# A change to a kernel

A Trainium2 kernel in raw Bass. Each change is traced through the code before it is run; then its result is given, and at the end why.

## The inputs

From the reference program:

~~~python
D_MODEL = 1024
BATCH = 1
SEQ = 512
DEPTH = 1
N_HEADS = 8
N_KV = 2
GQ = N_HEADS // N_KV
HD = 64
Q_WIDTH = N_HEADS * HD
KV_WIDTH = N_KV * HD
WINDOW = 128
BLK = 128
N_FGROUPS = 4
FG_DIM = 128
F_WIDTH = N_FGROUPS * FG_DIM
N_BUCKETS = 32
MAX_DIST = 128
D_FF = 2816
EPS = 1e-6
NEG = -1e30
IN_WIDTH = Q_WIDTH + 2 * KV_WIDTH + F_WIDTH + 2 * D_MODEL
kernel_name = "hybrid_window_gqa_fnet_gated_macaron"
_drawn_inputs = setup_inputs
def setup_inputs(seed: int = 0) -> dict:
    key = jax.random.key(seed)
    ks = jax.random.split(key, 20)
    f32 = jnp.float32
    def w(k, shape, fan_in):
        return jax.random.normal(k, shape, f32) * (fan_in ** -0.5)
    def gain(k, shape):
        return 1.0 + 0.02 * jax.random.normal(k, shape, f32)
    return {
        "x": jax.random.normal(ks[0], (BATCH, SEQ, D_MODEL), f32),
        "g_ffn1": gain(ks[1], (DEPTH, D_MODEL)),
        "w_up1": w(ks[2], (DEPTH, D_MODEL, 2 * D_FF), D_MODEL),
        "w_down1": w(ks[3], (DEPTH, D_FF, D_MODEL), D_FF),
        "g_mix": gain(ks[4], (DEPTH, D_MODEL)),
        "w_in": w(ks[5], (DEPTH, D_MODEL, IN_WIDTH), D_MODEL),
        "b_gate": 0.01 * jax.random.normal(ks[6], (DEPTH, 2 * D_MODEL), f32),
        "sink": 0.5 * jax.random.normal(ks[7], (DEPTH, N_HEADS), f32),
        "rel_bias": 0.5 * jax.random.normal(ks[8], (N_BUCKETS, N_HEADS), f32),
        "w_branch_a": w(ks[9], (DEPTH, Q_WIDTH, D_MODEL), Q_WIDTH),
        "w_branch_b": w(ks[10], (DEPTH, F_WIDTH, D_MODEL), F_WIDTH),
        "w_out": w(ks[11], (DEPTH, D_MODEL, D_MODEL), D_MODEL),
        "g_ffn2": gain(ks[12], (DEPTH, D_MODEL)),
        "w_up2": w(ks[13], (DEPTH, D_MODEL, 2 * D_FF), D_MODEL),
        "w_down2": w(ks[14], (DEPTH, D_FF, D_MODEL), D_FF),
        "g_final": gain(ks[15], (D_MODEL,)),
    }
def setup_inputs(seed=0):
    import zlib
    import numpy as np
    out = dict(_drawn_inputs(seed))
    spreads = {}
    factors = {'g_ffn1': 6.11,
     'g_mix': 7.208,
     'b_gate': 64.0,
     'sink': 8.0,
     'g_ffn2': 7.717,
     'g_final': 8.168}
    for name, (base, spread) in spreads.items():
        noise = np.random.default_rng([zlib.crc32(name.encode()), seed]).standard_normal(out[name].shape)
        drawn = base * np.exp(spread * noise) if base else spread * noise
        out[name] = __import__('jax').numpy.asarray(drawn.astype(out[name].dtype))
    for name, factor in factors.items():
        out[name] = (out[name] * factor).astype(out[name].dtype)
    return out
~~~

## The kernel

This version passes the check below. Parts that the changes do not touch are left out, as marked.

~~~python
from contextlib import ExitStack
import numpy as np
import concourse.bass as bass
from concourse import mybir
F32 = mybir.dt.float32
F32R = mybir.dt.float32r
ACT = mybir.ActivationFunctionType
ALU = mybir.AluOpType
P = 128
SEQ, D_MODEL, D_FF = 512, 1024, 2816
N_HEADS, N_KV, HD = 8, 2, 64
GQ = N_HEADS // N_KV
BLK = WINDOW = 128
N_BUCKETS, MAX_DIST = 32, 128
N_FGROUPS, FG_DIM = 4, 128
# ... lines 16 to 19 left out
TB = SEQ // P
# ... lines 21 to 40 left out
G_END = G_DOWN[1] + SLOTS * DK
# ... lines 42 to 51 left out
NORM_FFN1, NORM_MIX, NORM_FFN2, NORM_FINAL = range(4)
B_SUM, B_RSTD = [4, 0, 4, 4], [5, 1, 5]
B_F, B_POS, B_COS, B_SIN, B_VT = [4, 5, 6, 7], [4, 5], 6, 7, 3
B_S = 4
B_PT, B_O = [2, 6], 3
B_B = [0, 1, 7]
HALF = SEQ // 2
# ... lines 59 to 61 left out
HK = DK // 2
# ... lines 63 to 65 left out
NHALF = SEQ // 2
# ... lines 67 to 87 left out
def shape_constants():
    n, k = np.arange(NHALF)[:, None], np.arange(NHALF + 1)[None, :]
    turn = 2 * np.pi * ((n * k) % SEQ) / SEQ
    scale = 1.0 / np.sqrt(SEQ * FG_DIM)
# ... lines 92 to 169 left out
def build(nc, io):
# ... lines 171 to 178 left out
    with ExitStack() as ctx:
# ... lines 180 to 182 left out
        def place(name, shape, dt, offset=None):
            here = at[0] if offset is None else offset
            size = int(np.prod(shape[1:])) * 4
            t = nc.alloc_sbuf_tensor_at(name, shape, dt, offset=here)
            if offset is None:
                at[0] = here + (size + 31) // 32 * 32
            return t, here, (size + 31) // 32 * 32
        cos_t, _, _ = place("cos_t", [P, NHALF + 2], F32)
        consts, _, _ = place("consts", [P, ROWS], F32)
        warm, _, _ = place("warm", [P, 2], F32)
        sink, _, _ = place("sink", [P, N_HEADS], F32)
        half, _, _ = place("half", [P, TB], F32)
        var, _, _ = place("var", [P, TB], F32)
        rinv, _, _ = place("rinv", [P, TB], F32)
        mx, _, _ = place("mx", [P, 2, GQ], F32)
        negm, _, _ = place("negm", [P, 2, GQ], F32)
        sdiff, _, _ = place("sdiff", [P, 2, GQ], F32)
        psumr, _, _ = place("psumr", [P, 2, GQ], F32)
        esink, _, _ = place("esink", [P, 2, GQ], F32)
        den, _, _ = place("den", [P, 2, GQ], F32)
        rden, _, _ = place("rden", [P, 2, GQ], F32)
        at[0] = (at[0] + TILE_AT - 1) // TILE_AT * TILE_AT
        xT, _, _ = place("xT", [P, DK * SEQ], F32)
        h_hi, h_at, _ = place("h_hi", [P, DK * SEQ], F32R)
        h_lo, _, _ = place("h_lo", [P, DK * SEQ], F32R)
        t_sum, _, _ = place("t_sum", [P, 8, HK, HALF], F32, h_at)
        t_lo, _, _ = place("t_lo", [P, 7, HK, HALF], F32R, h_at)
        raw, _, _ = place("raw", [P, SLOTS, DK, P], F32)
        w_hi, _, _ = place("w_hi", [P, SLOTS, DK, P], F32R)
        w_lo, _, _ = place("w_lo", [P, SLOTS, DK, P], F32R)
        rstd, _, _ = place("rstd", [P, SEQ], F32)
        ssum, ssum_at, _ = place("ssum", [P, SEQ], F32)
        sq, _, _ = place("sq", [P, 2, SEQ], F32)
# ... lines 216 to 223 stand in the diff
        assert br_at + SEQ * 4 == ua_at + 3 * SEQ * 4
        gate_t, up_t = [ga_t, gb_t], [ua_t, ub_t]
        s_a, _, _ = place("s_a", [P, GQ, 3 * BLK], F32, ssum_at)
        s_b, _, _ = place("s_b", [P, GQ, 3 * BLK], F32, ua_at)
        s_t = [s_a, s_b]
        uv_t, _, _ = place("uv_t", [P, 3, SEQ], F32, ssum_at)
# ... lines 230 to 236 stand in the diff
        a_t, _, _ = place("a_t", [P, FK * SEQ], F32, al_at)
        hf_at = al_at + (FK - 2 * DK) * SEQ * 4
        assert FK - 2 * DK >= DIRECT
        hf_hi, _, _ = place("hf_hi", [P, DK * SEQ], F32R, hf_at)
        hf_lo, _, _ = place("hf_lo", [P, DK * SEQ], F32R, hf_at + DK * SEQ * 4)
        t_hi, _, t_size = place("t_hi", [P, 7, HK, HALF], F32R, act_at)
        raw_b, _, raw_size = place("raw_b", [P, SLOTS, DK, P], F32, act_at + t_size)
# ... lines 244 to 247 left out
        x_rows, _, xr_size = place("x_rows", [P, TB, D_MODEL], F32, act_at)
        gain_rows, gr_at, gr_size = place("gain_rows", [DK, P], F32, h_at)
        table_b, tb_at, tb_size = place("table_b", [N_BUCKETS, N_HEADS], F32, gr_at + gr_size)
        onehot, _, _ = place("onehot", [N_BUCKETS, NREL + 1], F32, tb_at + tb_size)
# ... lines 252 to 257 left out
        kp_hi, _ = reuse("kp_hi", [P, N_KV, SEQ], F32R)
        kp_lo, _ = reuse("kp_lo", [P, N_KV, SEQ], F32R)
        v_st, _ = reuse("v_st", [P, N_KV, TB, P], F32R)
# ... lines 261 to 263 left out
        qo_hi, _ = reuse("qo_hi", [P, GQ, SEQ], F32R)
        qo_lo, _ = reuse("qo_lo", [P, GQ, SEQ], F32R)
        fy_hi, _ = reuse("fy_hi", [P, N_FGROUPS, SEQ], F32R)
        fy_lo, _ = reuse("fy_lo", [P, N_FGROUPS, SEQ], F32R)
        tab_at = here[0]
        tab_hi, _ = reuse("tab_hi", [P, TABLE], F32R)
        tab_lo, _ = reuse("tab_lo", [P, TABLE], F32R)
        uv_lo, _ = reuse("uv_lo", [P, 2 * TP, SEQ], F32R)
        tab_raw, _, _ = place("tab_raw", [P, TABLE], F32, bias_at)
        pt_hi, pt_at, pt_size = place("pt_hi", [P, 2, GQ * BLK], F32R, uv_at)
        pt_lo, _, _ = place("pt_lo", [P, 2, GQ * BLK], F32R, uv_at + pt_size)
        mix_b, _, _ = place("mix_b", [P, DK * SEQ], F32, tab_at)
        m_hi, _, m_size = place("m_hi", [P, DK * SEQ], F32R, act_at)
        m_lo, _, _ = place("m_lo", [P, DK * SEQ], F32R, act_at + m_size)
        y_rows, _, _ = place("y_rows", [P, TB, D_MODEL], F32, h_at)
        banks = [ctx.enter_context(nc.psum_tensor(f"bank{i}", [P, SEQ], F32)) for i in range(8)]
        def sem(name):
            return ctx.enter_context(nc.semaphore(name))
# ... lines 282 to 289 left out
        ident_ready, fills_ready = sem("ident_ready"), sem("fills_ready")
        sum_added, rinv_ready = sem("sum_added"), sem("rinv_ready")
# ... lines 292 to 295 left out
        pt_hi_ready, o_hi_ready, eo_hi_ready = sem("pt_hi_ready"), sem("o_hi_ready"), sem("eo_hi_ready")
        f_copied, uv_hi_ready, edges_ready = sem("f_copied"), sem("uv_hi_ready"), sem("edges_ready")
        cos_copied, y_hi_ready, m_hi_ready = sem("cos_copied"), sem("y_hi_ready"), sem("m_hi_ready")
        last_squared, y_rows_ready, scaled_act = sem("last_squared"), sem("y_rows_ready"), sem("scaled_act")
# ... lines 300 to 306 stand in the diff
        pt_lo_ready, o_lo_ready, eo_lo_ready = sem("pt_lo_ready"), sem("o_lo_ready"), sem("eo_lo_ready")
        uv_formed, uv_lo_ready = sem("uv_formed"), sem("uv_lo_ready")
        y_ready, y_lo_ready = sem("y_ready"), sem("y_lo_ready")
        last_updated, last_scaled = sem("last_updated"), sem("last_scaled")
# ... lines 311 to 313 left out
        sum_done, rstd_done, v_turned = sem("sum_done"), sem("rstd_done"), sem("v_turned")
# ... lines 315 to 323 left out
        block = ctx.enter_context(nc.Block())
# ... lines 325 to 329 left out
        def h_of(n):
            return (h_hi, h_lo) if n == NORM_MIX else (hf_hi, hf_lo)
# ... lines 332 to 343 left out
        def half_rows(v):
            return slice(v * HD, (v + 1) * HD)
# ... lines 346 to 352 left out
        @block.sync
        def _(sp):
# ... lines 355 to 358 left out
            def up(r, it, j, n=0):
                g = G_UP[r] + j
                col = it * (2 * P) + (j // 2) * P + (j % 2) * D_FF
                cols = slice(col, col + P) if isinstance(it, int) else bass.ds(sp.snap(col), P)
# ... lines 363 to 454 left out
            for h in range(2):
                for c in range(2):
                    cols = slice(c * D_MODEL // 2, (c + 1) * D_MODEL // 2)
                    sp.wait_ge(scaled_dve, 2 * h + c + 1)
                    sp.dma_start(ov[:, 2 * h, cols], y_rows[:, 2 * h, cols]).then_inc(out_stored, 16)
            sp.wait_ge(out_stored, 16 * 2 * TB)
        @block.scalar
        def _(act):
            def copy(dst, src, scale=1.0):
                return nc.scalar.activation(dst, src, ACT.Copy, scale=scale)
            def split_hi(g, it=0, n=0):
# ... lines 466 to 475 left out
                at_a = g - G_A if not static or n == 0 else g + n * it - G_A
                if 0 <= at_a < 2 * DK and at_a % 2:
                    turn_ = at_a // SLOTS + (0 if static else it)
                    act.wait_ge(a_second[at_a % SLOTS // 2], 16 * turn_ + 16)
# ... lines 480 to 485 stand in the diff
            def residual(n, m, odd, first=False):
                if n < NORM_FINAL:
                    copy(tile(h_of(n)[0], m), tile(xT, m), scale=gain(n, m)).then_inc(h_hi_ready, 1)
                else:
                    copy(gate_t[odd][:, :], tile(xT, m), scale=gain(n, m)).then_inc(h_hi_ready, 1)
                square(tile(xT, m), odd, first)
            def square(src, odd, first):
                nc.scalar.activation(ssum[:, :] if first else sq[:, odd, :], src, ACT.Square).then_inc(sq_ready, 1)
            act.dma_start(gain_rows[:, :], io["g_ffn1"][0].rearrange("(r p) -> r p", p=P)).then_inc(gain_landed, 16)
            act.wait_ge(fills_ready, 1)
            nc.scalar.activation(warm[:, :], ones[:, 0:2], ACT.Silu)
            act.wait_ge(gain_ready, 1)
            def x_hi(m):
                act.wait_ge(turned, m + 1)
                copy(tile(hf_hi, m), banks[x_bank(m)][:, :], scale=gain(NORM_FFN1, m)).then_inc(h_hi_ready, 1)
            def x_square(m):
                act.wait_ge(x_ready, m + 1)
                square_free(NORM_FFN1, m)
# ... lines 504 to 510 left out
                    split_hi(piece[1])
            def direct_hi(r, j):
                split_hi(G_UP[r] + j)
            def silu(r, d):
# ... lines 515 to 522 stand in the diff
                if r == 0:
                    act.wait_ge(row_ready, 1)
                    act.dma_start(bias_rows, bias_row[:, :]).then_inc(bias_stored, 16)
                t_rounded(r, T_B11)
                direct_hi(r, 8)
                t_rounded(r, T_1)
                t_rounded(r, T_B21)
                direct_hi(r, 9)
# ... lines 531 to 533 left out
                direct_hi(r, 10)
# ... lines 535 to 537 left out
                direct_hi(r, 11)
# ... lines 539 to 543 left out
            def t_rounded(r, t):
# ... lines 545 to 547 left out
                copy(t_hi[:, t, :, :], t_sum[:, t, :, :]).then_inc(t_hi_ready, 1)
            def group_hi(r, q, group, it=0):
# ... lines 550 to 561 left out
                copy(w_hi[:, slot, 0:nk, :], pair_raw[q % 2][:, slot, 0:nk, :]).then_inc(w_hi_ready, 1)
            def first_product(r, q, it=0):
# ... lines 564 to 566 left out
                copy(p1_t[:, q % 2, :], banks[W_X[q % 2]][:, 0:HALF]).then_inc(p1_ready, 1)
            def silu_c11(r, q, it=0):
# ... lines 569 to 573 left out
                nc.scalar.activation(gate_t[q % 2][:, 0:HALF], banks[W_X[q % 2]][:, 0:HALF],
                                     ACT.Silu).then_inc(c11_read, 1)
            def silu_c12(r, q, it=0):
                act.wait_ge(c12_ready, PAIRS * r + q + 1 + 2 * it)
                nc.scalar.activation(gate_t[q % 2][:, HALF:SEQ], gate_t[q % 2][:, HALF:SEQ],
                                     ACT.Silu).then_inc(gates_ready, 1)
# ... lines 580 to 588 left out
            def a_rounded(r, c):
# ... lines 590 to 600 left out
                copy(a_hi[:, tiles], a_t[:, tiles]).then_inc(a_hi_ready, 1)
# ... lines 602 to 623 left out
            def turned_rows(m, odd):
                act.wait_ge(y_turned, m + 1)
                dst = y_rows[:, :, m * P:(m + 1) * P] if isinstance(m, int) else y_rows[:, :, bass.ds(m * P, P)]
                copy(dst, banks[6 + odd][:, :].rearrange("p (t d) -> p t d", t=TB)).then_inc(y_rows_ready, 1)
            def ffn_down(r, it, first=False, last=False, n=2 * SLOTS):
                for j in range(2):
                    g, m = G_DOWN[r] + SLOTS * j, 2 * it + j
                    ahead = not (r == 1 and last and j == 1)
# ... lines 632 to 638 left out
                    nrm = NORM_MIX if r == 0 else NORM_FINAL
# ... lines 640 to 644 left out
            for r in range(2):
# ... lines 646 to 656 left out
                ffn_down(r, DK // 2 - 1, last=True)
# ... lines 658 to 660 left out
                for step in mixer_schedule(MIXER_SCALAR):
                    kind = step[0]
                    if kind == "f":
                        grp = step[1]
                        if grp == N_FGROUPS - 1:
                            act.wait_ge(rinv_ready, NORM_MIX + 1)
                            for t in range(TP):
                                act.wait_ge(f_done, t + 1)
                                copy(gate_t[t][:, :], banks[B_F[t]][:, :], scale=rinv[:, t:t + 1]).then_inc(f_copied, 1)
                            for nth, i in enumerate((0, 2, 1, 3)):
# ... lines 671 to 676 stand in the diff
                    elif kind == "k":
                        act.wait_ge(out_read, O_K + 1)
                        for v in range(N_KV):
                            for to in range(2):
                                last = copy(kp_hi[half_rows(to), v, :], ga_t[half_rows(v), :])
                        last.then_inc(proj_hi_ready, 1)
# ... lines 683 to 690 left out
                    elif kind == "q_round":
                        c = step[1]
                        act.wait_ge(out_read, O_Q + c + 1)
                        for v in range(N_KV):
                            last = copy(q_of[v][half_rows(v), c, :], gate_t[(c + 1) % 2][half_rows(v), :])
                        last.then_inc(proj_hi_ready, 1)
                    elif kind == "turn_v":
                        act.wait_ge(v_turned, 1)
                        v_rows = banks[B_VT][:, :].rearrange("p (t d) -> p t d", t=TB)
                        for v in range(N_KV):
                            last = copy(v_st[:, v, :, half_rows(v)], v_rows[:, :, half_rows(v)])
                        last.then_inc(v_hi_ready, 1)
                    elif kind == "channels":
# ... lines 704 to 707 left out
                        copy(cos_t[:, :], banks[B_COS][:, 0:NHALF + 2]).then_inc(cos_copied, 1)
                        act.wait_ge(cos_copied, grp + 1)
                        copy(y_t[:, 0:NHALF + 1:NHALF], cos_t[:, P:2 * P + 1:P]).then_inc(edges_ready, 1)
                    elif kind == "y_round":
# ... lines 712 to 714 left out
                        copy(fy_hi[:, grp, :], y_t[:, :]).then_inc(y_hi_ready, 1)
                    elif kind == "positions":
                        grp = step[1]
                        act.wait_ge(pos_done, grp + 1)
                        copy(fy_hi[:, grp, :], banks[B_POS[grp % 2]][:, :]).then_inc(eo_hi_ready, 1)
# ... lines 720 to 728 left out
                    elif kind == "turn":
# ... lines 730 to 733 left out
                        copy(pt_hi[:, t % 2, :], banks[B_PT[t % 2]][:, :]).then_inc(pt_hi_ready, 1)
                    elif kind == "sum":
# ... lines 736 to 741 left out
                        copy(y_t[half_rows(kv), :], banks[B_O][half_rows(1 - kv), :]).then_inc(o_shifted, 1)
# ... lines 743 to 755 left out
                def mix(pair, n=SLOTS):
                    for i in range(2):
# ... lines 758 to 766 left out
                        copy(tile(m_hi, m), up_t[i][:, :]).then_inc(m_hi_ready, 1)
# ... lines 768 to 770 left out
                for m in range(DK):
                    act.wait_ge(out_read, O_OUT + m + 1)
                    copy(tile(hf_hi, m), tile(xT, m), scale=gain(NORM_FFN2, m)).then_inc(h_hi_ready, 1)
                    split_hi(G_OUT + m + SLOTS)
                    square_free(NORM_FFN2, m)
                    square(tile(xT, m), m % 2, m == 0)
            for h in range(2):
                cols, blocks = slice(h * HALF, (h + 1) * HALF), slice(2 * h, 2 * h + 2)
                square_free(NORM_FINAL, DK - 1)
# ... lines 780 to 783 left out
                copy(y_rows[:, blocks, (DK - 1) * P:DK * P],
                     banks[7][:, cols].rearrange("p (t d) -> p t d", t=2)).then_inc(y_rows_ready, 1)
                act.wait_ge(rinv_ready, NORM_FINAL + 1 + h)
                act.wait_ge(y_rows_ready, DK + h)
                t = 2 * h + 1
                for c in range(2):
                    half_cols = slice(c * D_MODEL // 2, (c + 1) * D_MODEL // 2)
                    part = y_rows[:, t, half_cols]
                    copy(part, part, scale=rinv[:, t:t + 1]).then_inc(scaled_act, 1)
                    act.wait_ge(scaled_act, 2 * h + c + 1)
                    act.dma_start(ov[:, t, half_cols], part).then_inc(out_stored, 16)
        @block.vector
        def _(dve):
            vec = nc.vector
            def split_lo(g, it=0, n=0):
# ... lines 799 to 801 left out
                vec.tensor_tensor(w_lo[:, s, 0:nk, :], raw[:, s, 0:nk, :], w_hi[:, s, 0:nk, :].bitcast(F32),
                                  ALU.subtract).then_inc(w_lo_ready, 1)
            def lo(dst, full, hi):
                return vec.tensor_tensor(dst, full, hi.bitcast(F32), ALU.subtract)
            def new_h_lo(n, m):
                dve.wait_ge(h_hi_ready, m + (DK * n + 1))
                hi_t, lo_t = h_of(n)
                vec.scalar_tensor_tensor(out=tile(lo_t, m), in0=tile(xT, m), scalar=gain(n, m),
                                         in1=tile(hi_t, m).bitcast(F32), op0=ALU.mult,
                                         op1=ALU.subtract).then_inc(h_lo_ready, 1)
            def norm_factors(n):
                mean(n)
                diagonal(n)
# ... lines 815 to 823 stand in the diff
                dve.wait_ge(rstd_ready, n + 1)
            def mean(n, blocks=(0, TB), nth=0):
                t0, t1 = blocks
                dve.wait_ge(sum_done, n + 1 + nth)
                vec.tensor_scalar(var[:, t0:t1], banks[B_SUM[n]][:, 2 * t0:2 * t1:2], 1.0 / D_MODEL, EPS, ALU.mult,
                                  ALU.add).then_inc(var_ready, 1)
# ... lines 830 to 832 left out
            for piece in X_ORDER:
                m = piece[1]
                if piece[0] == "h":
                    dve.wait_ge(h_hi_ready, m + 1)
                    vec.scalar_tensor_tensor(out=tile(hf_lo, m), in0=banks[x_bank(m)][:, :], scalar=gain(NORM_FFN1, m),
                                             in1=tile(hf_hi, m).bitcast(F32), op0=ALU.mult,
                                             op1=ALU.subtract).then_inc(h_lo_ready, 1)
# ... lines 840 to 845 left out
            def gate(r, d):
                dve.wait_ge(w_used, G_UP[r] + 2 * d + 1)
                vec.tensor_tensor(gate_t[d % 2][:, :], banks[(O_UP[r] + 2 * d) % BANKS][:, :], rstd[:, :],
                                  ALU.mult).then_inc(out_read, 1)
            def up(r, d):
                dve.wait_ge(w_used, G_UP[r] + 2 * d + 2)
                vec.tensor_tensor(up_t[d % 2][:, :], banks[(O_UP[r] + 2 * d + 1) % BANKS][:, :], rstd[:, :],
                                  ALU.mult).then_inc(out_read, 1)
            def swish(r, d):
                dve.wait_ge(out_read, O_UP[r] + 2 * d + 2)
                dve.wait_ge(silu_ready, DIRECT * r + d + 1)
                vec.tensor_tensor(tile(a_t, d), gate_t[d % 2][:, :], up_t[d % 2][:, :],
                                  ALU.mult).then_inc(product_ready, 1)
            def constants():
                dve.wait_ge(consts_turned, 1)
                vec.tensor_copy(consts[:, DK:ROWS], banks[6][:, 0:ROWS - DK]).then_inc(consts_ready, 1)
                dve.wait_ge(fills_ready, 3)
# ... lines 863 to 865 left out
            def direct_pairs(r):
                nrm = NORM_FFN1 if r == 0 else NORM_FFN2
# ... lines 868 to 914 left out
            def normed_h(n, m):
                left, right = (T_B11, T_B12) if m < HK else (T_B21, T_B22)
                dst = t_sum[:, left:right + 1:right - left, m % HK, :]
                vec.scalar_tensor_tensor(out=dst, in0=halves(tile(xT, m)), scalar=gain(n, m), in1=halves(rstd[:, :]),
                                         op0=ALU.mult, op1=ALU.mult).then_inc(normed, 1)
# ... lines 920 to 924 left out
            def sums(r, q, it=0):
# ... lines 926 to 929 left out
                vec.tensor_tensor(s13[:, HK:DK, :], a11, a21, ALU.subtract).then_inc(s13_ready, 1)
                vec.tensor_tensor(s13[:, 0:HK, :], a21, a22, ALU.add).then_inc(s13_ready, 1)
            def group_lo(r, q, group, it=0):
# ... lines 933 to 937 left out
                vec.tensor_tensor(w_lo[:, slot, 0:nk, :], pair_raw[q % 2][:, slot, 0:nk, :],
                                  w_hi[:, slot, 0:nk, :].bitcast(F32), ALU.subtract).then_inc(w_lo_ready, 1)
# ... lines 940 to 956 left out
            def swiglu(r, q, it=0):
# ... lines 958 to 960 left out
                vec.tensor_tensor(tile(a_t, DIRECT + q + 2 * it), gate_t[q % 2][:, :], up_t[q % 2][:, :],
                                  ALU.mult).then_inc(win_ready, 1)
# ... lines 963 to 1022 left out
            for r in range(2):
# ... lines 1024 to 1034 left out
                for step in mixer_schedule(MIXER_VECTOR):
# ... lines 1036 to 1061 left out
                    elif kind == "k_rest":
                        dve.wait_ge(proj_hi_ready, 1)
                        for v in range(N_KV):
                            for to in range(2):
                                last = lo(kp_lo[half_rows(to), v, :], ga_t[half_rows(v), :], kp_hi[half_rows(v), v, :])
# ... lines 1067 to 1080 left out
                    elif kind == "q_rest":
                        c = step[1]
                        dve.wait_ge(proj_hi_ready, 2 + c)
                        for v in range(N_KV):
                            last = lo(q_of[v][half_rows(1 - v), c, :], gate_t[(c + 1) % 2][half_rows(v), :],
                                      q_of[v][half_rows(v), c, :])
                        last.then_inc(proj_lo_ready, 1)
                    elif kind == "turn_v":
                        dve.wait_ge(v_hi_ready, 1)
                        v_rows = banks[B_VT][:, :].rearrange("p (t d) -> p t d", t=TB)
                        for v in range(N_KV):
                            last = lo(v_st[:, v, :, half_rows(1 - v)], v_rows[:, :, half_rows(v)],
                                      v_st[:, v, :, half_rows(v)])
                        last.then_inc(v_lo_ready, 1)
# ... lines 1095 to 1124 left out
                    elif kind == "max":
# ... lines 1126 to 1131 left out
                        vec.tensor_scalar(negm[:, b, :], mx[:, b, :], -1.0, None, ALU.mult).then_inc(max_ready, 1)
                        vec.tensor_tensor(sdiff[:, b, :], sk, mx[:, b, :], ALU.subtract).then_inc(max_ready, 1)
                    elif kind == "normalize":
# ... lines 1135 to 1142 left out
                        for c in range(GQ):
                            sc = s_t[b][:, c, 0:width]
                            last = vec.tensor_scalar(sc, sc, rden[:, b, c:c + 1], None, ALU.mult)
                        last.then_inc(probs_ready, 1)
# ... lines 1147 to 1155 left out
                    elif kind == "keep":
                        u = step[1]
                        nb, kv = u // N_KV, u % N_KV
                        cols = slice(nb * BLK, (nb + 1) * BLK)
# ... lines 1160 to 1162 left out
                    elif kind == "gate_b":
# ... lines 1164 to 1168 left out
                        vec.tensor_tensor(gate_t[i][:, :], banks[B_B[n % 3]][:, :], rstd[:, :], ALU.mult).then_inc(out_read, 1)
                    elif kind == "take_b":
# ... lines 1171 to 1174 left out
                        vec.tensor_tensor(tile(mix_b, 2 * pair + i), bank[:, :], gate_t[i][:, :],
                                          ALU.mult).then_inc(out_read, 1)
                def mix(pair, n=SLOTS):
                    for i in range(2):
# ... lines 1179 to 1182 left out
                        vec.tensor_tensor(gate_t[i][:, :], banks[o % BANKS][:, :], rstd[:, :], ALU.mult).then_inc(out_read, 1)
                        dve.wait_ge(gate_ready, m + (DK + 1))
                        dve.wait_ge(w_used, g + 2 + n * pair)
                        vec.tensor_tensor(up_t[i][:, :], banks[(o + 1) % BANKS][:, :], gate_t[i][:, :],
                                          ALU.mult).then_inc(out_read, 1)
# ... lines 1188 to 1195 left out
                for m in range(DK):
                    dve.wait_ge(w_used, G_OUT + m + 1)
                    residual(NORM_FFN2, m, O_OUT + m, 1.0)
                    dve.wait_ge(out_read, O_OUT + m + 1)
                    new_h_lo(NORM_FFN2, m)
                    split_lo(G_OUT + m + SLOTS)
            for h in range(2):
                tail = slice((DK - 1) * SEQ + h * HALF, (DK - 1) * SEQ + (h + 1) * HALF)
                cols = slice(h * HALF, (h + 1) * HALF)
                dve.wait_ge(last_done, h + 1)
                vec.scalar_tensor_tensor(out=xT[:, tail], in0=banks[last_bank(h)][:, cols], scalar=0.5, in1=xT[:, tail],
                                         op0=ALU.mult, op1=ALU.add).then_inc(last_updated, 1)
                dve.wait_ge(last_updated, h + 1)
                vec.tensor_scalar(gate_t[1][:, cols], xT[:, tail], gain(NORM_FINAL, DK - 1), None,
                                  ALU.mult).then_inc(last_scaled, 1)
                mean(NORM_FINAL, (2 * h, 2 * h + 2), h)
                dve.wait_ge(rinv_ready, NORM_FINAL + 1 + h)
                dve.wait_ge(y_rows_ready, DK + h)
                t = 2 * h
                for c in range(2):
                    part = y_rows[:, t, c * D_MODEL // 2:(c + 1) * D_MODEL // 2]
                    vec.tensor_scalar(part, part, rinv[:, t:t + 1], None, ALU.mult).then_inc(scaled_dve, 1)
        @block.gpsimd
        def _(pool):
            nc.gpsimd.memset(ident[:, :], 0.0).then_inc(ident_ready, 1)
            pool.wait_ge(ident_ready, 1)
            nc.gpsimd.affine_select(out=ident[:, :], in_=ident[:, :], compare_op=ALU.not_equal, fill=1.0, base=0,
                                    pattern=[[-1, P]], channel_multiplier=1).then_inc(ident_ready, 1)
            nc.gpsimd.memset(ones[:, :], 1.0).then_inc(fills_ready, 1)
            nc.gpsimd.memset(half[:, :], -0.5).then_inc(fills_ready, 1)
            nc.gpsimd.memset(bias_row[:, :], NEG).then_inc(fills_ready, 1)
            pool.wait_ge(fills_ready, 3)
            for n in range(4):
                for m in range(1, DK - 1 if n == NORM_FINAL else DK):
                    pool.wait_ge(sq_ready, DK * n + m + 1)
                    if m > 1:
                        pool.wait_ge(sum_added, (DK - 1) * n + m - 1)
                    nc.gpsimd.tensor_tensor(ssum[:, :], ssum[:, :], sq[:, m % 2, :], ALU.add).then_inc(sum_added, 1)
                for i in range(2 if n == NORM_FINAL else 1):
                    blocks = slice(2 * i, 2 * i + 2) if n == NORM_FINAL else slice(0, TB)
                    pool.wait_ge(var_ready, n + 1 + i)
                    nc.gpsimd.tensor_tensor(rinv[:, blocks], var[:, blocks], half[:, blocks],
                                            ALU.pow).then_inc(rinv_ready, 1)
                if n in (NORM_FFN1, NORM_FFN2):
                    r = 0 if n == NORM_FFN1 else 1
                    for i, (to, one, two) in enumerate(((T_1, T_B12, T_B11), (T_2, T_B22, T_1), (T_4, T_B21, T_2),
# ... lines 1242 to 1245 left out
                        nc.gpsimd.tensor_tensor(t_sum[:, to, :, :], t_sum[:, one, :, :], t_sum[:, two, :, :],
                                                ALU.subtract).then_inc(t_formed, 1)
                    for q in range(PAIRS):
# ... lines 1249 to 1252 left out
                        nc.gpsimd.tensor_tensor(s2, a22, s3, ALU.subtract).then_inc(s2_ready, 1)
                        pool.wait_ge(s2_ready, PAIRS * r + q + 1)
                        nc.gpsimd.tensor_tensor(blk[:, pair_slot(r, G3), 0:HK, :], a12, s2,
                                                ALU.subtract).then_inc(s4_ready, 1)
        @block.tensor
        def _(pe):
            def passes(out_ap, pairs, lo_ready=None, first=True, last=True):
# ... lines 1260 to 1264 left out
                for i, (w, x_) in enumerate(pairs):
                    mm = nc.tensor.matmul(out_ap, w[1], x_[0], start=False, stop=last and i == len(pairs) - 1)
                return mm
            def granule(g, out_ap, x_parts, first=True, last=True, it=0, n=0, tiles=None, x_ready_at=None, done=True,
# ... lines 1269 to 1273 left out
                for i, k in enumerate(tiles):
# ... lines 1275 to 1280 left out
                    mm = nc.tensor.matmul(out_ap, w_hi[:, s, k, :], xl, start=False, stop=False)
                    if by_tile:
                        if i == 0:
                            pe.wait_ge(w_lo_ready, g + 1 + n * it)
                        mm = nc.tensor.matmul(out_ap, w_lo[:, s, k, :], xh, start=False,
                                              stop=last and i == len(tiles) - 1)
# ... lines 1287 to 1290 left out
                for i, k in enumerate(() if by_tile else tiles):
                    mm = nc.tensor.matmul(out_ap, w_lo[:, s, k, :], x_parts(k)[0], start=False,
                                          stop=last and i == len(tiles) - 1)
                if done:
                    mm.then_inc(w_used, 1)
                return mm
# ... lines 1297 to 1303 left out
                    pe.wait_ge(h_lo_ready, DK * n + k + 1)
                return wait
            def sum_squares(n):
                pe.wait_ge(sum_added, (DK - 1) * (n + 1))
                if n == NORM_FFN1:
                    pe.wait_ge(x_ready, DK)
                for t in range(TB):
                    mm = nc.tensor.matmul(banks[B_SUM[n]][:, 2 * t:2 * t + 2], ssum[:, t * P:(t + 1) * P], ones[:, 0:2],
# ... lines 1312 to 1319 stand in the diff
                if m >= X_BANKS:
                    pe.wait_ge(x_ready, m - X_BANKS + 1)
                for t in range(TB):
                    mm = nc.tensor.transpose(banks[x_bank(m)][:, t * P:(t + 1) * P],
                                             x_rows[:, t, m * P:(m + 1) * P], ident[:, :])
                mm.then_inc(turned, 1)
            def warm_up(count):
                for _ in range(count):
                    nc.tensor.matmul(banks[1][:, 0:P], ones[:, :], ones[:, :], start=True, stop=True)
            pe.wait_ge(fills_ready, 1)
            warm_up(6)
            pe.wait_ge(ident_ready, 2)
            pe.wait_ge(gain_landed, 16)
            nc.tensor.transpose(banks[0][:, 0:DK], gain_rows[:, :], ident[0:DK, 0:DK]).then_inc(gain_turned, 1)
            for m in range(X_BANKS):
                x_tile(m)
            def other_constants():
                pe.wait_ge(rows_landed, 16 * 4)
                nc.tensor.transpose(banks[6][:, 0:ROWS - DK], rows[0:ROWS - DK, 0:P], ident[0:ROWS - DK, 0:ROWS - DK]
# ... lines 1339 to 1345 left out
            def ffn_up(r, it, first=False, n=SLOTS):
                nrm = NORM_FFN1 if r == 0 else NORM_FFN2
# ... lines 1348 to 1361 left out
            def product(r, q, it, group, at_, t, out_ap, first=True):
# ... lines 1363 to 1374 left out
                for k in range(HK):
                    mm = nc.tensor.matmul(out_ap, w_lo[:, slot, at_ + k, :], hi[:, k, :], start=False, stop=k == HK - 1, skip_group_check=not first)
                return mm
# ... lines 1378 to 1403 left out
            def turn_rows(m, odd):
                pe.wait_ge(h_hi_ready, m + (DK * NORM_FINAL + 1))
                if not isinstance(m, int) or m >= 2:
                    pe.wait_ge(y_rows_ready, m - 1)
                for t in range(TB):
                    mm = nc.tensor.transpose(banks[6 + odd][:, t * P:(t + 1) * P],
                                             gate_t[odd][:, t * P:(t + 1) * P], ident[:, :])
                mm.then_inc(y_turned, 1)
# ... lines 1412 to 1432 left out
            for r in range(2):
# ... lines 1434 to 1447 left out
                def f_rows(j):
# ... lines 1449 to 1461 left out
                    for t in range(TB):
                        for kk in range(2):
                            mm = nc.tensor.matmul(banks[B_F[t]][:, :], rows_of(h_hi, 2 * j + kk, t), group_of_four(w_lo, slot, kk),
                                                  start=False, stop=j == N_FGROUPS - 1 and kk == 1)
                        if j == N_FGROUPS - 1 and t < TB - 1:
                            mm.then_inc(f_done, 1)
                    mm.then_inc(w_used, 1)
                for step in mixer_schedule(MIXER_TENSOR):
# ... lines 1470 to 1479 left out
                    elif kind in ("k", "v", "q"):
# ... lines 1481 to 1483 left out
                        if kind == "v":
                            pe.wait_ge(rstd_ready, NORM_MIX + 1)
# ... lines 1486 to 1488 left out
                    elif kind == "turn_v":
                        pe.wait_ge(out_read, O_V + 1)
                        for t in range(TB):
                            mm = nc.tensor.transpose(banks[B_VT][:, t * P:(t + 1) * P], ua_t[:, t * P:(t + 1) * P],
                                                     ident[:, :])
                        mm.then_inc(v_turned, 1)
                    elif kind == "channels":
# ... lines 1496 to 1503 left out
                        for at_, part, o_ap in ((FG_DIM, of_sines, of_sines(banks[B_SIN][:, :])),
                                                (0, of_cosines, banks[B_COS][:, 0:NHALF + 2])):
                            ch = slice(CH_AT + at_, CH_AT + at_ + FG_DIM)
                            mm = passes(o_ap, [((tab_hi[:, ch], tab_lo[:, ch]),
                                                (part(fy_hi[:, grp, :]), part(fy_lo[:, grp, :])))])
                        mm.then_inc(ch_done, 1)
                    elif kind == "positions":
# ... lines 1511 to 1517 left out
                        for even in range(2):
# ... lines 1519 to 1523 left out
                            mm = passes(banks[B_POS[grp % 2]][:, even * NHALF:(even + 1) * NHALF], pairs)
                        mm.then_inc(pos_done, 1)
# ... lines 1526 to 1541 left out
                    elif kind == "turn":
# ... lines 1543 to 1550 left out
                        for c in range(GQ):
                            mm = nc.tensor.transpose(banks[B_PT[t % 2]][:, c * BLK:(c + 1) * BLK],
                                                     s_t[u % 2][:, c, b * BLK:(b + 1) * BLK], ident[:, :])
                        mm.then_inc(pt_done, 1)
# ... lines 1555 to 1571 left out
                    elif kind == "gate_b":
# ... lines 1573 to 1576 left out
                        granule(G_B + n, banks[B_B[n % 3]][:, :], h_parts, first=quarter == 0, last=quarter == 3,
                                tiles=range(2 * quarter, 2 * quarter + 2), done=quarter == 3)
                    elif kind == "branch_b":
# ... lines 1580 to 1586 left out
                        granule(G_B + n, banks[B_B[n % 3]][:, :],
                                lambda k: (fy_hi[:, k, :], fy_lo[:, k, :]), first=half_ == 0, last=half_ == 1,
                                tiles=range(2 * half_, 2 * half_ + 2), done=half_ == 1)
                with pe.Fori(0, DK // 2) as pair:
                    pe.wait_ge(pt_lo_ready, turn_index(TB * N_KV, 0))
                    for j in range(SLOTS):
                        if j == 1:
                            pe.wait_ge(o_lo_ready, TB * N_KV)
# ... lines 1595 to 1609 left out
            def finish(h):
                pe.wait_ge(sum_added, (DK - 1) * (NORM_FINAL + 1) - 1)
                if h:
                    pe.wait_ge(var_ready, NORM_FINAL + 1)
                for last_one in (False, True):
                    if last_one:
                        pe.wait_ge(last_squared, h + 1)
                    for t in (2 * h, 2 * h + 1):
                        squares = sq[:, 1, t * P:(t + 1) * P] if last_one else ssum[:, t * P:(t + 1) * P]
                        mm = nc.tensor.matmul(banks[B_SUM[NORM_FINAL]][:, 2 * t:2 * t + 2], squares, ones[:, 0:2],
                                              start=not last_one and t == 2 * h, stop=last_one and t == 2 * h + 1)
                mm.then_inc(sum_done, 1)
                pe.wait_ge(last_scaled, h + 1)
                pe.wait_ge(y_rows_ready, DK - 2 + h)
                for t in (2 * h, 2 * h + 1):
                    mm = nc.tensor.transpose(banks[7][:, t * P:(t + 1) * P], gate_t[1][:, t * P:(t + 1) * P],
                                             ident[:, :])
                mm.then_inc(y_turned, 1)
            pe.wait_ge(out_read, O_DOWN[1] + DK - 2)
            for h in range(2):
                for j in range(SLOTS):
                    def parts(k, tiles=DOWN_TILES[j]):
                        cols = slice(tiles[k] * SEQ + h * HALF, tiles[k] * SEQ + (h + 1) * HALF)
                        return a_hi[:, cols], a_lo[:, cols]
                    mm = granule(G_END - SLOTS + j, banks[last_bank(h)][:, h * HALF:(h + 1) * HALF], parts,
                                 first=j == 0, last=j == SLOTS - 1, done=False)
                    if j == SLOTS - 1:
                        mm.then_inc(last_done, 1)
# ... lines 1638 to 1658 left out
~~~

## The check

Each version is built for the chip and then run in the instruction-level simulator with its race detector on. The run must end, and the outputs must be finite and agree with the reference within bounds. A version can fail by a data race, a semaphore race, a deadlock, NaN or inf, wrong values, a read of memory that it has not written, or a refusal by the build. The simulator fills memory that was never written with NaN and refuses most reads of bytes that still belong to an earlier tile.

## Change 1, to the kernel above

~~~diff
--- before.py
+++ after.py
@@ -216,8 +216,10 @@
         p1_t, _, p1_size = place("p1_t", [P, 2, HALF], F32, ssum_at)
         u2_t, _, u2_size = place("u2_t", [P, 2, HALF], F32, ssum_at + p1_size)
         u3_t, _, _ = place("u3_t", [P, HALF], F32, ssum_at + p1_size + u2_size)
-        ga_t, _, _ = place("ga_t", [P, SEQ], F32)
-        gb_t, _, _ = place("gb_t", [P, SEQ], F32)
+        ga_t, ga_at, _ = place("ga_t", [P, SEQ], F32)
+        gb_t, gb_at, _ = place("gb_t", [P, SEQ], F32)
+        diag_hi, _, _ = place("diag_hi", [P, SEQ], F32R, ga_at)
+        diag_lo, _, _ = place("diag_lo", [P, SEQ], F32R, gb_at)
         ua_t, ua_at, _ = place("ua_t", [P, SEQ], F32)
         ub_t, _, _ = place("ub_t", [P, SEQ], F32)
         bias_row, br_at, _ = place("bias_row", [N_HEADS, SEQ], F32)
@@ -230,7 +232,8 @@
         y_t, _, _ = place("y_t", [P, SEQ], F32)
         rows = y_t
         ident, _, _ = place("ident", [P, P], F32)
-        ones, _, _ = place("ones", [P, P], F32)
+        ones_r, ones_at, _ = place("ones_r", [P, P], F32R)
+        ones, _, _ = place("ones", [P, P], F32, ones_at)
         assert at[0] % (TILE_AT // 2) == 0
         a_hi, act_at, a_size = place("a_hi", [P, FK * SEQ], F32R)
         a_lo, al_at, _ = place("a_lo", [P, FK * SEQ], F32R)
@@ -300,7 +303,8 @@
         w_lo_ready, h_lo_ready, x_ready = sem("w_lo_ready"), sem("h_lo_ready"), sem("x_ready")
         out_read, product_ready, a_lo_ready = sem("out_read"), sem("product_ready"), sem("a_lo_ready")
         gain_ready, consts_ready, row_ready = sem("gain_ready"), sem("consts_ready"), sem("row_ready")
-        var_ready, diag_ready, rstd_ready = sem("var_ready"), sem("diag_ready"), sem("rstd_ready")
+        var_ready, rstd_ready = sem("var_ready"), sem("rstd_ready")
+        diag_hi_ready, diag_lo_ready = sem("diag_hi_ready"), sem("diag_lo_ready")
         proj_lo_ready, v_lo_ready, tab_lo_ready = sem("proj_lo_ready"), sem("v_lo_ready"), sem("tab_lo_ready")
         v_hi_ready = sem("v_hi_ready")
         s_read, max_ready, den_ready, probs_ready = sem("s_read"), sem("max_ready"), sem("den_ready"), sem("probs_ready")
@@ -480,6 +484,11 @@
                 if g >= SLOTS:
                     act.wait_ge(w_used, g - SLOTS + 1 + n * it)
                 copy(w_hi[:, s, 0:nk, :], raw[:, s, 0:nk, :]).then_inc(w_hi_ready, 1)
+            def diagonal_hi(n):
+                act.wait_ge(rinv_ready, n + 1)
+                for t in range(TB):
+                    last = copy(diag_hi[:, t * P:(t + 1) * P], ident[:, :], scale=rinv[:, t:t + 1])
+                last.then_inc(diag_hi_ready, 1)
             def square_free(n, m):
                 if not isinstance(m, int) or m >= 3:
                     act.wait_ge(sum_added, m + ((DK - 1) * n - 2))
@@ -515,8 +524,10 @@
                 act.wait_ge(out_read, O_UP[r] + 2 * d + 1)
                 nc.scalar.activation(gate_t[d % 2][:, :], gate_t[d % 2][:, :], ACT.Silu).then_inc(silu_ready, 1)
             def direct_pairs(r):
-                for j in (4, 5, 6):
-                    direct_hi(r, j)
+                direct_hi(r, 4)
+                direct_hi(r, 5)
+                diagonal_hi(NORM_FFN1 if r == 0 else NORM_FFN2)
+                direct_hi(r, 6)
                 silu(r, 0)
                 silu(r, 1)
                 direct_hi(r, 7)
@@ -671,6 +682,8 @@
                                 act.wait_ge(uv_formed, nth + 1)
                                 copy(uv_hi[:, i, :], uv_of(i)).then_inc(uv_hi_ready, 1)
                         split_hi(G_F + grp + SLOTS)
+                        if grp == 0:
+                            diagonal_hi(NORM_MIX)
                         if grp == 1:
                             act.wait_ge(tables_landed, 16)
                             copy(tab_hi[:, :], tab_raw[:, :]).then_inc(tab_hi_ready, 1)
@@ -815,9 +828,12 @@
                 factors(n)
             def diagonal(n):
                 dve.wait_ge(rinv_ready, n + 1)
+                dve.wait_ge(diag_hi_ready, n + 1)
                 for t in range(TB):
-                    last = vec.tensor_scalar(gb_t[:, t * P:(t + 1) * P], ident[:, :], rinv[:, t:t + 1], None, ALU.mult)
-                last.then_inc(diag_ready, 1)
+                    block = slice(t * P, (t + 1) * P)
+                    last = vec.scalar_tensor_tensor(out=diag_lo[:, block], in0=ident[:, :], scalar=rinv[:, t:t + 1],
+                                                    in1=diag_hi[:, block].bitcast(F32), op0=ALU.mult, op1=ALU.subtract)
+                last.then_inc(diag_lo_ready, 1)
             def factors(n):
                 dve.wait_ge(rstd_done, n + 1)
                 vec.tensor_copy(rstd[:, :], banks[B_RSTD[n]][:, :]).then_inc(rstd_ready, 1)
@@ -1312,8 +1328,10 @@
                                           start=True, stop=True)
                 mm.then_inc(sum_done, 1)
             def spread_factors(n):
-                pe.wait_ge(diag_ready, n + 1)
-                nc.tensor.matmul(banks[B_RSTD[n]][:, :], ones[:, :], gb_t[:, :], start=True, stop=True).then_inc(rstd_done, 1)
+                pe.wait_ge(diag_hi_ready, n + 1)
+                nc.tensor.matmul(banks[B_RSTD[n]][:, :], ones_r[:, :], diag_hi[:, :], start=True, stop=False)
+                pe.wait_ge(diag_lo_ready, n + 1)
+                nc.tensor.matmul(banks[B_RSTD[n]][:, :], ones_r[:, :], diag_lo[:, :], start=False, stop=True).then_inc(rstd_done, 1)
             def x_tile(m):
                 if m % 2 == 0:
                     pe.wait_ge(x_landed[m // 2], 16)
~~~

### Trace

1. The diff, in order.
 - Placement: `diag_hi` (F32R, 2048 bytes per partition) lies over `ga_t`, `diag_lo` over `gb_t`; nothing grows.
 - `ones_r` (F32R) and `ones` (F32) share 512 bytes.
 - Semaphores: `diag_ready` goes; `diag_hi_ready` and `diag_lo_ready` come.
 - Scalar: `diagonal_hi(n)` is new: wait on `rinv_ready`, four copies of `ident` scaled by `rinv` into `diag_hi`, one increment.
 - Scalar calls: between `direct_hi(r, 5)` and `direct_hi(r, 6)`, and in the mixer's "f" step at `grp == 0`.
 - Vector: `diagonal(n)` now writes the remainder into `diag_lo`.
 - Tensor: `spread_factors(n)` becomes two F32R matmuls into `banks[B_RSTD[n]]`, banks 5, 1, 5.

2. Values. Block t of `diag_hi` is rounded(ident × rinv[:, t]). The vector instruction forms `(ident * rinv) - diag_hi`, so hi + lo gives the factor up to the rounding of the remainder. `ones_r[:, :]` as the stationary operand sums over the 128 partitions: output row m, column t*128+p becomes rinv[p, t] for every m. That is what the old single F32 matmul produced. 1.0 is a power of two, so rounding loses nothing. Off-diagonal entries are 0·rinv = 0 and 0 − 0 = 0, finite because `rinv` is finite. Values close.

3. Accumulation. The first matmul has `start=True, stop=False`, the second `start=False, stop=True`, both over [128, 512] F32, which is 2048 bytes and one bank. The Trainium skill, in its PSUM page, says that a first-flagged matmul clears the written-bits of the bank and sets those it writes, and that the next one without the flag adds where they are set. No other matmul is printed between the two on the tensor queue. The vector copy waits for `rstd_done`, attached to the second. The sum is complete when read.

4. Operand legality. A scaled scalar copy into F32R occurs in `copy(tile(h_of(n)[0], m), tile(xT, m), scale=gain(n, m))`. A `scalar_tensor_tensor` with F32R output and a bitcast `in1` occurs in `new_h_lo`. The new lines have those forms with [128, 128] operands. `rinv[:, t:t+1]` is a [P, 1] operand. Neither vector nor scalar touches PSUM here. Both matmul operands are F32R, so dtypes are not mixed.

5. Who writes `ones_r`? Only `nc.gpsimd.memset(ones[:, :], 1.0).then_inc(fills_ready, 1)`, under the F32 name at the same address. The bytes are written, and the tensor queue passes `pe.wait_ge(fills_ready, 1)` before any matmul. Is an increment from another memset able to satisfy that wait? The three fills sit on one gpsimd queue with `ones` first. Besides, `rinv` follows `pool.wait_ge(fills_ready, 3)`, so every read of `ones_r` comes after all three fills through `diag_hi_ready`. No NaN read. Whether the builder asks that an F32R operand be written as F32R under its own name is a different question; the Trainium skill does not say. This stays a residual risk, because other printed F32R operands are written through F32R names.

6. Semaphore counts. `diagonal_hi` runs for FFN1, MIX, FFN2, which is n = 0, 1, 2, one increment each: values 1, 2, 3. Waits are `n + 1`, and one engine increments each semaphore in queue order. `diag_lo_ready` likewise gives 1, 2, 3. Four copies precede each increment and only the last carries it. The scalar queue is strict FIFO on the engine, and the same shape stands in the `k` rounding with `last.then_inc(proj_hi_ready, 1)`. On vector, `last` is the fourth block too. `rinv_ready` is incremented once for each of n = 0, 1, 2, so a wait at n+1 sees its own norm.

7. New writes into `ga_t` at FFN1. Does anybody still hold it? The first printed vector write is `gate(0, 0)` into `gate_t[0]`, multiplied by `rstd`. `factors(0)` waits `rstd_done >= 1`, which follows the second matmul and hence both reads of the tensor engine; `diagonal` read `diag_hi` earlier, and its completion is behind `diag_lo_ready`. The scalar `silu(r, 0)` waits for `out_read`, so it is later too. Before that, `residual` uses `gate_t` only for NORM_FINAL. It closes for n = 0.

8. `ga_t` at FFN2. The last mix pair reads `gate_t[0]` when forming `up_t[0]`, followed by `out_read`. Scalar copies `up_t[i]` into `m_hi`, then the output projections need all of `m_hi`, then residuals, squares, `sum_added`, `sum_done`, `var_ready`, `rinv_ready`. The scalar wait `act.wait_ge(rinv_ready, n + 1)` with n = 2 is downstream of that chain. No write overtakes a reader.

9. `ga_t` at MIX. The swiglu reads of `gate_t[0]` lie ahead of the down projection and its residual, so ahead of `rinv` for n = 1. Afterwards scalar writes `copy(gate_t[t][:, :], banks[B_F[t]][:, :], ...)` at grp 3 after `f_done >= t + 1`. Could this overwrite `diag_hi` before the tensor engine reads it? It is safe if `spread_factors(NORM_MIX)` stands before the last `f_rows` on the tensor queue, since matmuls complete in order. That call is in lines left out. The old code had the same question for `gb_t` with `f_done >= 2`: both `f_done` 1 and 2 come from the one last `f_rows` call. If its spread stands before that call, `ga_t` is covered as `gb_t` was. An order where the spread follows the uv forming would break it, and the printed lines do not exclude that.

10. Deadlock at MIX. Scalar at grp 0 first does `split_hi(G_F + 0 + SLOTS)`, then waits for `rinv_ready >= 2`. This needs the mean by vector and `sum_squares(1)` by tensor. Squares and `h_hi` of NORM_MIX are produced by scalar during the down projection, so they are not behind the wait. Granules up to `G_F + SLOTS` are already split. A vector mean placed behind `split_lo` of the grp 1 granule, or a sum placed behind work needing that granule, would close a cycle; the schedule is left out.

11. Deadlock in `direct_pairs`. Granules 4 and 5 have their hi part before `diagonal_hi`. Granules 4 and 5 likely follow the sum in bank 4 and the spread in bank 5 on the tensor queue. The tensor engine therefore likely needs no granule 6 before the spread. Vector's `diagonal` waits for `diag_hi_ready`, which needs only `rinv` and earlier scalar work; `mean` precedes it in `norm_factors`. The exact place of the vector call is left out, and a `split_lo(6)` ahead of `mean` would be needed for a cycle.

12. Removed names: `diag_ready` had one incrementer in `diagonal` and one waiter in `spread_factors`; both are replaced. `gb_t` is still named in `gate_t`. The write of `diag_lo` keeps the place and moment on the vector queue that the `gb_t` write had, only later by one wait.

13. Weighing. No fault is established. The arithmetic, counts, bank use and FFN overlays close. The riskiest new access is the scalar write of `diag_hi` over `ga_t` in the mixer: its start is closed by `act.wait_ge(rinv_ready, n + 1)`, while its lifetime up to the grp 3 copies rests on `act.wait_ge(f_done, t + 1)` and an unprinted spread position. Next comes the F32R name of `ones`, written only as F32, and then a wait cycle in the hidden schedule. The forecast is that the version passes.

Verdict before the run: it passes the check (chance of passing: 64 in 100).

### Result

The version read memory that it had not written, or went out of bounds.

~~~text
RuntimeError: Attempt to read data for sbuf tensor ones_r_89 (id: 46) accessed memory that's potentially conflicting with
  - ones_90 (line 186, 
~~~

## Trying a fix

Step 5 left the fault open: `ones_r_89` (id 46) in the cut message is read in `spread_factors`, while `ones_90` (line 186) owns the shared bytes through its memset. The repair can supply one allocation, written as F32R, with F32 reads as a bitcast; separate storage could disturb the alignment assertion.

~~~diff
--- before.py
+++ after.py
@@ -233,6 +233,6 @@
         rows = y_t
         ident, _, _ = place("ident", [P, P], F32)
-        ones_r, ones_at, _ = place("ones_r", [P, P], F32R)
-        ones, _, _ = place("ones", [P, P], F32, ones_at)
+        ones_r, _, _ = place("ones_r", [P, P], F32R)
+        ones = ones_r[:, :].bitcast(F32)
         assert at[0] % (TILE_AT // 2) == 0
         a_hi, act_at, a_size = place("a_hi", [P, FK * SEQ], F32R)
@@ -306,4 +306,5 @@
         var_ready, rstd_ready = sem("var_ready"), sem("rstd_ready")
         diag_hi_ready, diag_lo_ready = sem("diag_hi_ready"), sem("diag_lo_ready")
+        ones_ready = sem("ones_ready")
         proj_lo_ready, v_lo_ready, tab_lo_ready = sem("proj_lo_ready"), sem("v_lo_ready"), sem("tab_lo_ready")
         v_hi_ready = sem("v_hi_ready")
@@ -503,4 +504,6 @@
             act.dma_start(gain_rows[:, :], io["g_ffn1"][0].rearrange("(r p) -> r p", p=P)).then_inc(gain_landed, 16)
             act.wait_ge(fills_ready, 1)
+            copy(ones_r[:, :], ga_t[:, 0:P]).then_inc(ones_ready, 1)
+            act.wait_ge(ones_ready, 1)
             nc.scalar.activation(warm[:, :], ones[:, 0:2], ACT.Silu)
             act.wait_ge(gain_ready, 1)
@@ -1238,5 +1241,5 @@
             nc.gpsimd.affine_select(out=ident[:, :], in_=ident[:, :], compare_op=ALU.not_equal, fill=1.0, base=0,
                                     pattern=[[-1, P]], channel_multiplier=1).then_inc(ident_ready, 1)
-            nc.gpsimd.memset(ones[:, :], 1.0).then_inc(fills_ready, 1)
+            nc.gpsimd.memset(ga_t[:, 0:P], 1.0).then_inc(fills_ready, 1)
             nc.gpsimd.memset(half[:, :], -0.5).then_inc(fills_ready, 1)
             nc.gpsimd.memset(bias_row[:, :], NEG).then_inc(fills_ready, 1)
@@ -1345,5 +1348,5 @@
                 for _ in range(count):
                     nc.tensor.matmul(banks[1][:, 0:P], ones[:, :], ones[:, :], start=True, stop=True)
-            pe.wait_ge(fills_ready, 1)
+            pe.wait_ge(ones_ready, 1)
             warm_up(6)
             pe.wait_ge(ident_ready, 2)
~~~

One tensor now owns the bytes, its only writer is a scalar copy into F32R, and both the warm activation and the tensor queue wait for that copy. The seed borrows idle `ga_t`, which is first overwritten after `rinv_ready`. No space is added. The new risks are slicing the bitcast view, a left-out use of `ones` or early use of `ga_t`, and a hidden wait cycle or bank order in the mixer. Passing is more likely than not. Chance of passing: 73 in 100.

The patched version passed the check.

The run confirms that one allocation answers the refusal; the patched version was not run on a chip. The patch removes the refusal and keeps both F32R matmuls. The shared bytes held 1.0 before it and hold 1.0 after it, so it quiets the check and mends nothing that a chip is shown to meet. It gives up the second name over `ones`. It adds more than the message asks for: a seed in `ga_t`, a scalar copy and `ones_ready`. The need of that copy is not proven.

## Why change 1 failed

The rule comes from the message and the stated check: the simulator refuses most reads of bytes that belong to one tensor under another tensor's name, whatever value they hold and however well the semaphores order them. Before the change, `ones` was the sole name placed there, and its fill and its reads used it. A bitcast is a view of the same tensor, so writer and reader share one owner. On this evidence only the checker objects; the version was not run on a chip.

The trace in hindsight. Step 5 went wrong. It found the very fact, that the only writer of the bytes is "under the F32 name at the same address", then wrote "The bytes are written" and "No NaN read", testing only for unwritten memory and for order. It turned the naming question into whether the builder wants an F32R writer, and left that as a residual risk. The check's other clause, a read of bytes that belong to another tile, was not applied, and step 13 ranked the point second.

The other new overlays differ, because `diag_hi` and `diag_lo` are each written under their own name before the matmuls read them.

The lifetime doubt of step 9 and the wait cycles of steps 10 and 11 concern lines that the patch does not touch, and the passing run of the patched version met none of them in the simulator.

To carry over. When a change places a second tensor over an existing one to get another dtype, check that each read uses the name through which the bytes were last written. In this simulator order and correct bytes did not suffice, while a bitcast view of one tensor passed.
